# Two-branch attention and recurrence block, top-routed experts, final RMS norm

A Trainium2 kernel in Tile, and a series of changes to it. Each change is traced through the code, then its result is given.

The kernel normalises 256 tokens and projects them through a ring of weight chunks, split into high and low float32r parts. During the projection it runs a stick-breaking attention branch and a gated recurrence branch, whose gated projections are summed ahead of the output projection. It then ranks experts in groups, gathers at most 64 tokens per expert with one-hot matmuls, and runs eight pairs of experts whose results accumulate in four PSUM banks; a dense fallback under `tc.If` covers an expert with more tokens. SBUF pool `bp` and PSUM pool `ps` have one slot per tag, so a tag passes to its next tile only when every access to the earlier one is done. The scheduler places the semaphores from the tracked accesses, while `tc.manual_schedule` covers the PE, whose instructions keep their written order.

## The inputs

The reference program's inputs, by name, type and shape:

~~~text
x: float32 [1, 256, 1024]
ln1_g: float32 [1, 1024]
w_in: float32 [1, 1024, 5632]
w_branch_sb: float32 [1, 512, 1024]
w_branch_hg: float32 [1, 512, 1024]
hg_norm_g: float32 [1, 512]
hg_lb_logits: float32 [2, 512]
w_out: float32 [1, 1024, 1024]
ln2_g: float32 [1, 1024]
w_router_group: float32 [1, 1024, 4]
b_router_group: float32 [1, 4]
w_router_expert: float32 [1, 1024, 16]
b_router_expert: float32 [1, 16]
w_exp_gate: float32 [1, 16, 1024, 512]
w_exp_up: float32 [1, 16, 1024, 512]
w_exp_down: float32 [1, 16, 512, 1024]
final_g: float32 [1024]
~~~

## The kernel

This version passes the check below.

~~~python
from contextlib import ExitStack
import concourse.bass as bass
import concourse.tile as tile
from concourse import mybir
from concourse.masks import make_identity
from concourse._compat import with_exitstack
F32 = mybir.dt.float32
F32R = mybir.dt.float32r
BF16 = mybir.dt.bfloat16
I32 = mybir.dt.int32
AF = mybir.ActivationFunctionType
ALU = mybir.AluOpType
AX = mybir.AxisListType
PSUM = bass.MemoryType.PSUM
P = 128
NTOK = 256
D = 1024
KT = D // P
NE = 16
DE = 512
CAP = 64
EPS = 1e-6
THRESH = CAP
@with_exitstack
def hybrid_kernel(ctx: ExitStack, tc: tile.TileContext, x, ln1_g, w_in, w_bsb, w_bhg, hg_norm_g,
                  hg_lb, w_out, ln2_g, w_rg, b_rg, w_re, b_re, w_gate, w_up, w_down, final_g, out):
    nc = tc.nc
    cp = ctx.enter_context(tc.tile_pool(name="cp", bufs=1))
    bp = ctx.enter_context(tc.tile_pool(name="bp", bufs=1, reuse_waits="tile"))
    ps = ctx.enter_context(tc.tile_pool(name="ps", bufs=1, space=PSUM, reuse_waits="tile"))
    x, ln1_g, w_in, w_bsb, w_bhg = x[0], ln1_g[0], w_in[0], w_bsb[0], w_bhg[0]
    hg_norm_g, w_out, ln2_g = hg_norm_g[0], w_out[0], ln2_g[0]
    w_rg, b_rg, w_re, b_re = w_rg[0], b_rg[0], w_re[0], b_re[0]
    w_gate, w_up, w_down = w_gate[0], w_up[0], w_down[0]
    out = out[0]
    special = []
    barrier = []
    def nosync(ins, after):
        tc.add_manual_dep(ins, after.name, mybir.DependencyInfo(
            mybir.DependencyClass.NoSync, mybir.DependencyReason.DATA), reason="table order")
    def act_set(name):
        ld = nc.scalar.preload_act_table_set(name).ins
        for i in special + barrier:
            nosync(ld, i)
        special.clear()
        barrier[:] = [ld]
    def act(out_, in_, func, **kw):
        i = nc.scalar.activation(out_, in_, func, **kw)
        if func in (AF.Exp, AF.Ln, AF.Sigmoid, AF.Silu):
            for b in barrier:
                nosync(i.ins, b)
            special.append(i.ins)
        return i
    EXPLN, SIGM, SILU = "natural_log_exp_and_others", "sigmoid_and_others", "silu_and_others"
    ctx.enter_context(tc.manual_schedule(engines={mybir.EngineType.PE}))
    def blk(tag, shape, dt=F32, name=None):
        return bp.tile([P] + list(shape), dt, name=name or tag, tag=tag)
    act_set(EXPLN)
    x2 = blk("x", [2, D], name="x2")
    xv = x.rearrange("(t p) d -> p t d", p=P)
    for t in range(2):
        nc.sync.dma_start(x2[:, t], xv[:, t])
    rowt = blk("w0", [2, P], name="rowt")
    rowa, rows = rowt[0:8, 0], rowt[0:20, 1]
    nc.scalar.dma_start(rowa, ln1_g.rearrange("(k p) -> k p", p=P))
    nc.scalar.dma_start(rows[0:8], hg_lb.rearrange("r (k p) -> (r k) p", p=P))
    nc.scalar.dma_start(rows[8:12], hg_norm_g.rearrange("(k p) -> k p", p=P))
    nc.scalar.dma_start(rows[12:20], ln2_g.rearrange("(k p) -> k p", p=P))
    ident = cp.tile([P, P], F32, name="ident")
    make_identity(nc, ident)
    epst = cp.tile([P, 1], F32, name="epst")
    nc.vector.memset(epst, EPS)
    LV = [1, 2, 4, 8, 16, 32, 64]
    cst = blk("cst", [2048], name="cst")
    m02 = cst[:, 0:384]
    trineg, negone, bones = (cst[:, 384 + P * i:384 + P * (i + 1)] for i in range(3))
    tro = cp.tile([P, 2, P], F32R, name="tro")
    trir, oner = tro[:, 0], tro[:, 1]
    bone2 = cst[:, 768:770]
    lmask = cst[:, 896:896 + 64 * len(LV)].rearrange("p (l n) -> p l n", n=64)
    nc.gpsimd.memset(m02, 1.0)
    for c0 in (0, 256):
        nc.gpsimd.affine_select(m02[:, c0:c0 + P], m02[:, c0:c0 + P], [[1, P]], ALU.is_gt, 0.0,
                                base=0, channel_multiplier=-1)
    nc.gpsimd.memset(trineg, -1.0)
    nc.gpsimd.affine_select(trineg, trineg, [[-1, P]], ALU.is_ge, 0.0, base=0, channel_multiplier=1)
    nc.vector.memset(negone, -1.0)
    nc.vector.tensor_copy(oner, negone)
    nc.vector.tensor_copy(trir, trineg)
    nc.vector.memset(bones, 0.0)
    nc.vector.memset(bone2, 0.0)
    for h in range(2):
        nc.vector.memset(bones[h * 64:h * 64 + 64, h * 64:h * 64 + 64], 1.0 / 64)
        nc.vector.memset(bone2[h * 64:h * 64 + 64, h:h + 1], 1.0)
    nc.gpsimd.memset(lmask, 1.0)
    for i, B in enumerate(LV):
        mv = lmask[:, i].rearrange("p (n b) -> p n b", b=B)
        n = 64 // B
        nc.gpsimd.affine_select(mv, mv, [[-2 * B, n], [0, B]], ALU.is_ge, 0.0, base=0,
                                channel_multiplier=1)
        nc.gpsimd.affine_select(mv, mv, [[2 * B, n], [0, B]], ALU.is_ge, 0.0, base=B - 1,
                                channel_multiplier=-1)
    iota1 = cp.tile([P, CAP], F32, name="iota1")
    nc.gpsimd.iota(iota1, [[1, CAP]], base=1, channel_multiplier=0,
                   allow_small_or_imprecise_dtypes=True)
    trib = cp.tile([P, P], BF16, name="trib")
    nc.gpsimd.memset(trib, 1.0)
    nc.gpsimd.affine_select(trib, trib, [[1, P]], ALU.is_gt, 0.0, base=0, channel_multiplier=-1)
    oneb = cp.tile([P, P], BF16, name="oneb")
    nc.vector.memset(oneb, 1.0)
    ltri = cp.tile([P, 4, 4], F32, name="ltri")
    nc.gpsimd.memset(ltri, 1.0)
    nc.gpsimd.affine_select(ltri, ltri, [[1, 4], [-1, 4]], ALU.is_gt, 0.0, base=0, channel_multiplier=0)
    def warm(n, tag):
        pw = ps.tile([P, P], F32, name="warm%d" % warm.n, tag=tag)
        warm.n += 1
        for i in range(n):
            nc.tensor.matmul(pw, ident, ident, start=True, stop=True)
    warm.n = 0
    warm(8, "A1")
    g1c = cp.tile([P, 8], F32, name="g1c")
    cols = cp.tile([P, 20], F32, name="cols")
    pcol = ps.tile([P, 32], F32, name="pcol", tag="D0")
    nc.tensor.transpose(pcol[:, 0:8], rowa, ident[:8, :8])
    with tc.high_priority():
        nc.vector.tensor_copy(g1c, pcol[:, 0:8])
    warm(5, "A1")
    def rms_scale(dst, ss, n, nm):
        v = cp.tile(list(ss.shape), F32, name="v_" + nm)
        y = cp.tile(list(ss.shape), F32, name="y_" + nm)
        act(y, ss, AF.Ln, bias=epst, scale=1.0 / n)
        nc.vector.tensor_scalar(v, ss, -0.5 / n, -0.5 * EPS, ALU.mult, ALU.add)
        act(y, y, AF.Exp, scale=-0.5)
        nc.vector.tensor_mul(v, v, y)
        nc.vector.tensor_mul(v, v, y)
        nc.vector.scalar_tensor_tensor(dst, v, 1.5, y, ALU.add, ALU.mult)
    ring = ["r%d" % i for i in range(3)]
    state = {"n": 0, "tags": list(ring)}
    def load(src, shape, tag=None, parts=1):
        tags = state["tags"]
        load.n += 1
        if tag is None:
            tag = tags[state["n"] % len(tags)]
            state["n"] += 1
        w = blk(tag, shape, name="wt%d" % load.n)
        if parts == 1:
            nc.sync.dma_start(w, src)
        return w
    load.n = 0
    def split(raw, shape, k, pieces=1):
        split.n += 1
        h = blk("sh%d" % (split.n % 2), shape, F32R, name="h%s" % k)
        l = blk("sl%d" % (split.n % 2), shape, F32R, name="l%s" % k)
        n = shape[0] // pieces
        for i in range(pieces):
            sl = slice(i * n, i * n + n)
            if pieces == 4 and i >= 2:
                nc.vector.tensor_copy(h[:, sl], raw[:, sl])
            else:
                act(h[:, sl], raw[:, sl], AF.Copy)
            (nc.gpsimd if pieces == 4 else nc.vector).tensor_sub(l[:, sl], raw[:, sl], h[:, sl].bitcast(F32))
        return h, l
    split.n = 0
    def mm3(dst, pairs):
        n = len(pairs)
        for i, ((ah, al), (bh, bl)) in enumerate(pairs):
            nc.tensor.matmul(dst, ah, bh, start=i == 0, stop=False)
            nc.tensor.matmul(dst, ah, bl, start=False, stop=False)
            nc.tensor.matmul(dst, al, bh, start=False, stop=i == n - 1)
    wv = w_in.rearrange("(k p) c -> p k c", p=P)
    COLS = [8, 9, 6, 7, 12, 13, 0, 2, 1, 3, 4, 5, 10, 11] + list(range(14, 22))
    chunks = {}
    def pre(n):
        if n < len(COLS):
            c = COLS[n]
            raw = load(wv[:, :, c * 256:(c + 1) * 256], [KT, 256])
            chunks[n] = split(raw, [KT, 256], "p%d" % c, pieces=4 if n == 0 else 2)
    hTH = blk("tH", [KT, NTOK], F32R, "hTH")
    hTL = blk("tL", [KT, NTOK], F32R, "hTL")
    xn = blk("m0", [2, D], name="xn")
    ss1 = cp.tile([P, 2], F32, name="ss1")
    for t in range(2):
        act(xn[:, t], x2[:, t], AF.Square, accum_out=ss1[:, t:t + 1])
        rms_scale(ss1[:, t:t + 1], ss1[:, t:t + 1], D, "n1%d" % t)
        nc.vector.tensor_scalar_mul(xn[:, t], x2[:, t], ss1[:, t:t + 1])
    pre(0)
    pts = [ps.tile([P, 2, NTOK], F32, name="pt%d" % k2, tag=["B0", "B1", "C0", "C1"][k2]) for k2 in range(4)]
    for t in range(2):
        for k in range(KT):
            nc.tensor.transpose(pts[k // 2][:, k % 2, t * P:(t + 1) * P], xn[:, t, k * P:(k + 1) * P], ident)
    for k in range(KT):
        pt = pts[k // 2][:, k % 2]
        act(hTH[:, k], pt, AF.Copy, scale=g1c[:, k:k + 1])
        nc.vector.scalar_tensor_tensor(hTL[:, k], pt, g1c[:, k:k + 1], hTH[:, k].bitcast(F32),
                                       ALU.mult, ALU.subtract)
    gsb = blk("gs", [KT, NTOK], name="gsb")
    ghg = blk("gh", [KT, NTOK], name="ghg")
    qkT = blk("m0", [2, 4, NTOK], name="qkT")
    vv = blk("m1", [2, 2, 512], name="vv")
    QZ = blk("m2", [4, 2, NTOK], name="QZ")
    kf = blk("m3", [2, 4, NTOK], name="kf")
    kS, fE = kf[:, 0], kf[:, 1]
    esg = blk("m4", [2, 4, NTOK], name="esg")
    sgt = esg[:, 1]
    qk0 = esg[:, 0]
    nc.gpsimd.memset(QZ, 0.0)
    qs = blk("m5", [4, NTOK], name="qs")
    ngc, g2c = cols[:, 8:12], cols[:, 12:20]
    lb = cp.tile([P, 4], F32, name="lb")
    oml = cp.tile([P, 4], F32, name="oml")
    def vectors():
        pcol = ps.tile([P, 32], F32, name="pcol2", tag="D0")
        nc.tensor.transpose(pcol[:, 0:20], rows, ident[:20, :20])
        nc.vector.tensor_copy(cols, pcol[:, 0:20])
        lbm = cp.tile([P, 4], F32, name="lbm")
        nc.vector.tensor_max(lbm, cols[:, 0:4], cols[:, 4:8])
        lbe = cp.tile([P, 2, 4], F32, name="lbe")
        for r in range(2):
            nc.vector.tensor_sub(lbe[:, r], cols[:, 4 * r:4 + 4 * r], lbm)
        act(lbe, lbe, AF.Exp)
        nc.vector.tensor_add(lbm, lbe[:, 0], lbe[:, 1])
        nc.vector.reciprocal(lbm, lbm)
        nc.vector.tensor_mul(lb, lbe[:, 0], lbm)
        nc.vector.tensor_scalar(oml, lb, -1.0, 1.0, ALU.mult, ALU.add)
        nc.vector.tensor_scalar_mul(ngc, ngc, -0.5)
    pps = {}
    def half(n, m, kind):
        wh, wl = chunks[n]
        if m == 0:
            pps[n] = ps.tile([P, 2, 256], F32, name="pp%d" % n, tag="A%d" % (n % 2))
        pp = pps[n]
        sl = slice(m * P, (m + 1) * P)
        if kind == "tok":
            mm3(pp[:, m], [((hTH[:, k, sl], hTL[:, k, sl]), (wh[:, k], wl[:, k])) for k in range(KT)])
        else:
            mm3(pp[:, m], [((wh[:, k, sl], wl[:, k, sl]), (hTH[:, k], hTL[:, k])) for k in range(KT)])
        return pp
    def ev_f(i, pp):
        sl = slice(2 * i, 2 * i + 2)
        act(fE[:, sl], pp, AF.Sigmoid)
        for j in range(2 * i, 2 * i + 2):
            nc.vector.tensor_scalar(fE[:, j], fE[:, j], oml[:, j:j + 1], lb[:, j:j + 1], ALU.mult, ALU.add)
        nc.vector.tensor_scalar(kS[:, sl], fE[:, sl], -1.0, 1.0, ALU.mult, ALU.add)
    def ev_q(i, pp):
        sl = slice(2 * i, 2 * i + 2)
        act(qs[:, sl], pp, AF.Sigmoid)
        nc.vector.tensor_mul(qs[:, sl], qs[:, sl], pp)
        nc.gpsimd.tensor_mul(qk0[:, sl], qs[:, sl], kS[:, sl])
        for h in range(2):
            r = slice(h * 64, h * 64 + 64)
            nc.vector.tensor_mul(QZ[r, sl, h], qs[r, sl], fE[r, sl])
    def ev_g(i, pp):
        sl = slice(2 * i, 2 * i + 2)
        act(sgt[:, sl], pp, AF.Sigmoid)
        for j in range(2):
            nc.vector.scalar_tensor_tensor(sgt[:, 2 * i + j], pp[:, j], ngc[:, 2 * i + j:2 * i + j + 1],
                                           sgt[:, 2 * i + j], ALU.mult, ALU.mult)
    at = blk("m6", [2, 8, P], name="at")
    m7 = blk("m7", [2, 1024], name="m7")
    ax = m7[:, 0].rearrange("p (h n) -> p h n", h=8)
    dg = cp.tile([P, 2, 8], F32, name="dg")
    E = {1: fE.rearrange("p a n -> p (a n)")}
    ebuf = m7[:, 1]
    def diag():
        pd = ps.tile([P, 2, 4, 2], F32, name="pd", tag="C0")
        for t in range(2):
            for hp in range(4):
                nc.tensor.matmul(pd[:, t, hp], qk0[:, hp, t * P:(t + 1) * P], bone2, start=True, stop=True)
        nc.vector.tensor_copy(dg, pd.rearrange("p t a b -> p t (a b)"))
        for t in range(2):
            nc.gpsimd.tensor_mul(at[:, t], ident[:, None, :].to_broadcast([P, 8, P]),
                                 dg[:, t, :, None].to_broadcast([P, 8, P]))
    marks = {}
    def level(i):
        B = LV[i]
        n = 64 // B
        for t in range(2):
            pl = ps.tile([P, 4, 2, 64], F32, name="pl%d_%d" % (i, t), tag="C%d" % t)
            for hp in range(4):
                rv = QZ[:, hp, :, t * P:(t + 1) * P].rearrange("p h (n two b) -> p h n two b", two=2, b=B)
                nc.tensor.matmul(pl[:, hp], kS[:, hp, t * P:(t + 1) * P], rv[:, :, :, 1, :],
                                 start=True, stop=True)
            av = at[:, t].rearrange("p h (n two b) -> p h n two b", two=2, b=B)[:, :, :, 1, :]
            nc.vector.copy_predicated(
                av,
                lmask[:, i].bitcast(I32).rearrange("p (n b) -> p n b", b=B)[:, None].to_broadcast([P, 8, n, B]),
                pl.rearrange("p a h (n b) -> p (a h) n b", b=B))
        nb = 256 // B // 2
        ev = E[B].rearrange("p (n two) -> p n two", two=2)
        kv = kS.rearrange("p a (n two b) -> p (a n) two b", two=2, b=B)[:, :, 0, :]
        marks["pool"] = nc.gpsimd.tensor_mul(kv, kv, ev[:, :, 1:2].to_broadcast([P, 4 * nb, B])).ins
        for h in range(2):
            r = slice(h * 64, h * 64 + 64)
            qv = QZ[r, :, h].rearrange("p a (n two b) -> p a n two b", two=2, b=B)[:, :, :, 1, :]
            e4 = E[B][r].rearrange("p (a n two) -> p a n two", a=4, two=2)[:, :, :, 0:1]
            nc.gpsimd.tensor_mul(qv, qv, e4.to_broadcast([64, 4, nb, B]))
        if B < 64:
            sz = 4 * nb
            E[2 * B] = ebuf[:, 1024 - 2 * sz:1024 - sz]
            nc.gpsimd.tensor_mul(E[2 * B], ev[:, :, 0], ev[:, :, 1])
    def cross():
        for g in range(2):
            pl = ps.tile([P, 2, 2, P], F32, name="px%d" % g, tag="C%d" % g)
            for j in range(2):
                hp = 2 * g + j
                nc.tensor.matmul(pl[:, j], kS[:, hp, 0:P], QZ[:, hp, :, P:256], start=True, stop=True)
            nc.vector.tensor_copy(ax[:, 4 * g:4 * g + 4], pl.rearrange("p a h n -> p (a h) n"))
    yhgs = []
    ysb = blk("ys", [2, 4, NTOK], F32R, "ysb")
    osb = blk("m5", [2, 4, NTOK], name="osb")
    pos, pms = {}, {}
    def hg_o(g):
        po = pos[g] = ps.tile([P, 2, NTOK], F32, name="po%d" % g, tag="C%d" % g)
        for j in range(2):
            hp = 2 * g + j
            for vt, src, c0, st, en in ((0, lambda hd: at[:, 0, hd], 0, True, True),
                                        (1, lambda hd: at[:, 1, hd], P, True, False),
                                        (0, lambda hd: ax[:, hd], P, False, True)):
                for h in range(2):
                    hd = 2 * hp + h
                    nc.tensor.matmul(po[h * 64:h * 64 + 64, j, c0:c0 + P], vv[:, 1, vt, hd * 64:hd * 64 + 64],
                                     src(hd), start=st, stop=en)
        s = slice(2 * g, 2 * g + 2)
        act(osb[:, 0, s], po, AF.Copy)
        nc.gpsimd.tensor_mul(osb[:, 1, s], osb[:, 0, s], osb[:, 0, s])
    def hg_m(g):
        s = slice(2 * g, 2 * g + 2)
        pm = ps.tile([P, 2, NTOK], F32, name="pm%d" % g, tag="B%d" % g)
        nc.tensor.matmul(pm, bones, osb[:, 1, s], start=True, stop=True)
        if not yhgs:
            yhgs.append([blk(tg, [4, NTOK], F32R, "yhg" + tg) for tg in ("yha", "yhb")])
        yhg = yhgs[0]
        rs, o = osb[:, 1, s], osb[:, 0, s]
        act(rs, pm, AF.Ln, bias=epst)
        act(rs, rs, AF.Exp, scale=-0.5)
        nt = blk("w%d" % g, [2, NTOK], name="nt%d" % g)
        act(nt, rs, AF.Square)
        nc.vector.scalar_tensor_tensor(nt, pm, EPS, nt, ALU.add, ALU.mult)
        nc.vector.scalar_tensor_tensor(rs, nt, -3.0, rs, ALU.add, ALU.mult)
        nc.gpsimd.tensor_mul(o, o, rs)
        nc.gpsimd.tensor_mul(o, o, sgt[:, s])
        act(yhg[0][:, s], o, AF.Copy)
        marks["dve"] = nc.vector.tensor_sub(yhg[1][:, s], o, yhg[0][:, s].bitcast(F32)).ins
    wks, us, zs = {}, {}, {}
    def sb_z(hp):
        wk = wks[hp] = blk("w%d" % (hp % 2), [2, 2, 384], name="sbw%d" % hp)
        us[hp] = [blk("yh" + "ab"[h], [2, 384], F32R, name="sbu%d%d" % (hp, h)) for h in range(2)]
        for h in range(2):
            r = slice(h * 64, h * 64 + 64)
            z = zs[hp, h] = ps.tile([P, 384], F32, name="z%d_%d" % (hp, h), tag="B%d" % h)
            nc.tensor.matmul(z[:, 0:256], qkT[r, 1, hp, 0:P], qkT[r, 0, hp, :], start=True, stop=False,
                             skip_group_check=True)
            nc.tensor.matmul(z[:, 256:384], qkT[r, 1, hp, P:256], qkT[r, 0, hp, P:256], start=False,
                             stop=False, skip_group_check=True)
        for h in range(2):
            u, z = wk[:, h, 0], zs[hp, h]
            uh, ul = us[hp][h][:, 0], us[hp][h][:, 1]
            act(u, z, AF.Abs)
            act(u, u, AF.Exp, scale=-1.0)
            act(u, u, AF.Ln, bias=1.0)
            nc.vector.scalar_tensor_tensor(u, z, 0.0, u, ALU.max, ALU.add)
            for c0 in (0, 256):
                nc.gpsimd.affine_select(u[:, c0:c0 + P], u[:, c0:c0 + P], [[1, P]], ALU.is_gt, 0.0,
                                        base=0, channel_multiplier=-1)
            act(uh, u, AF.Copy)
            nc.vector.tensor_sub(ul, u, uh.bitcast(F32))
    def sb_t(hp):
        for h in range(2):
            z = zs[hp, h]
            for i in range(2):
                u = us[hp][h][:, i]
                nc.tensor.matmul(z, trir, u, start=False, stop=False, skip_group_check=True)
                nc.tensor.matmul(z[:, 128:256], oner, u[:, 256:384], start=False, stop=i == 1,
                                 skip_group_check=True)
        for h in range(2):
            a, z = wks[hp][:, h, 1], zs[hp, h]
            act(a, z, AF.Exp)
            for c0 in (0, 256):
                nc.gpsimd.affine_select(a[:, c0:c0 + P], a[:, c0:c0 + P], [[1, P]], ALU.is_gt, 0.0,
                                        base=0, channel_multiplier=-1)
    def sb_av(hp):
        py = ps.tile([P, NTOK], F32, name="py%d" % hp, tag="D0")
        for kt, q0, c0, st in ((0, 0, 0, True), (1, P, 256, False)):
            for h in range(2):
                hd = 2 * hp + h
                nc.tensor.matmul(py[h * 64:h * 64 + 64, q0:256], vv[:, 0, kt, hd * 64:hd * 64 + 64],
                                 wks[hp][:, h, 1, c0:c0 + 256 - q0], start=st, stop=not st,
                                 skip_group_check=True)
        act(ysb[:, 0, hp], py, AF.Copy)
        nc.vector.tensor_sub(ysb[:, 1, hp], py, ysb[:, 0, hp].bitcast(F32))
    tasks = {(0, 0): [vectors], (4, 1): [diag], (5, 0): [lambda: level(0)], (6, 0): [lambda: level(1)], (7, 0): [lambda: level(2)],
             (8, 0): [lambda: sb_z(0)], (8, 1): [lambda: level(3)], (9, 0): [lambda: sb_t(0)],
             (9, 1): [lambda: level(4)], (10, 0): [lambda: sb_z(1)], (10, 1): [lambda: level(5)],
             (11, 0): [lambda: sb_t(1), lambda: sb_av(0)], (11, 1): [lambda: level(6)],
             (12, 0): [lambda: sb_z(2), lambda: sb_av(1)], (12, 1): [cross], (13, 0): [lambda: sb_t(2)],
             (13, 1): [lambda: sb_z(3)], (14, 0): [lambda: sb_av(2)], (14, 1): [lambda: sb_t(3)],
             (15, 0): [lambda: hg_o(0)], (15, 1): [lambda: sb_av(3), lambda: hg_o(1)],
             (16, 0): [lambda: hg_m(0)], (16, 1): [lambda: hg_m(1)]}
    SIG0 = 18
    for n in range(len(COLS)):
        pre(n + 1)
        if n == 6:
            act_set(EXPLN)
        if n == SIG0:
            act_set(SIGM)
        if n >= SIG0:
            s = slice(2 * (n - SIG0), 2 * (n - SIG0) + 2)
            act(gsb[:, s], gsb[:, s], AF.Sigmoid)
        for m in range(2):
            pp = half(n, m, "tok" if 10 <= n < 14 else "ch")
            if m == 1:
                i = n % 2
                sl = slice(2 * i, 2 * i + 2)
                cs = slice(i * 256, i * 256 + 256)
                if n == 0:
                    act_set(SIGM)
                if n < 2:
                    ev_f(i, pp)
                elif n < 4:
                    ev_q(i, pp)
                elif n < 6:
                    ev_g(i, pp)
                elif n < 10:
                    sl = slice(2 * (n // 8), 2 * (n // 8) + 2)
                    if i == 0:
                        nc.vector.tensor_scalar_mul(qkT[:, 0, sl], pp, 0.125)
                    else:
                        act(qkT[:, 1, sl], pp, AF.Copy)
                elif n < 14:
                    nc.vector.tensor_copy(vv[:, 0 if n < 12 else 1, :, cs], pp)
                else:
                    gt = gsb if n < 18 else ghg
                    s = slice(2 * ((n - 14) % 4), 2 * ((n - 14) % 4) + 2)
                    act(gt[:, s], pp, AF.Copy if n < SIG0 else AF.Sigmoid)
            for t in tasks.get((n, m), ()):
                t()
    wr = cp.tile([P, KT, 20], F32, name="wr")
    br = cp.tile([P, 20], F32, name="br")
    with tc.issue_after(marks["pool"]):
        nc.gpsimd.dma_start(wr[:, :, 0:4], w_rg.rearrange("(k p) e -> p k e", p=P))
        nc.gpsimd.dma_start(wr[:, :, 4:20], w_re.rearrange("(k p) e -> p k e", p=P))
        nc.gpsimd.dma_start(br[:, 0:4], b_rg.unsqueeze(0).to_broadcast([P, 4]))
        nc.gpsimd.dma_start(br[:, 4:20], b_re.unsqueeze(0).to_broadcast([P, 16]))
    with tc.issue_after(marks["dve"]):
        nc.vector.tensor_tensor(wr, wr, g2c[:, :, None].to_broadcast([P, KT, 20]), ALU.mult)
    mH = blk("tH", [KT, NTOK], F32R, "mH")
    mL = blk("tL", [KT, NTOK], F32R, "mL")
    wbv = [w.rearrange("(k p) c -> p k c", p=P) for w in (w_bsb, w_bhg)]
    wov = w_out.rearrange("(k p) c -> p k c", p=P)
    post = {}
    def pre2(n):
        if n < 4:
            raw = load(wbv[n // 2][:, :, (n % 2) * 512:(n % 2) * 512 + 512], [4, 512])
            post[n] = split(raw, [4, 512], "b%d" % n, pieces=2)
        elif n < 8:
            c = n - 4
            if c == 0:
                state["tags"], state["n"] = ["m0", "m2", "m3", "m6"], 0
            raw = load(wov[:, :, c * 256:(c + 1) * 256], [KT, 256])
            post[n] = split(raw, [KT, 256], "o%d" % c, pieces=2)
    rtag = state["n"] + 4
    pre2(0)
    for n in range(4):
        pre2(n + 1)
        b, c = n // 2, n % 2
        y, gt = (([ysb[:, 0], ysb[:, 1]], gsb), (yhgs[0], ghg))[b]
        wh, wl = post[n]
        for m2 in range(2):
            pp = ps.tile([P, 2, NTOK], F32, name="pb%d%d%d" % (b, c, m2), tag="A%d" % m2)
            for j in range(2):
                sl = slice((2 * m2 + j) * P, (2 * m2 + j + 1) * P)
                mm3(pp[:, j], [((wh[:, k, sl], wl[:, k, sl]), (y[0][:, k], y[1][:, k])) for k in range(4)])
            s = slice(4 * c + 2 * m2, 4 * c + 2 * m2 + 2)
            nc.vector.tensor_mul(gt[:, s], gt[:, s], pp)
            if b == 1:
                (nc.vector if n == 3 else nc.gpsimd).tensor_add(gt[:, s], gt[:, s], gsb[:, s])
                act(mH[:, s], gt[:, s], AF.Copy)
                nc.vector.tensor_sub(mL[:, s], gt[:, s], mH[:, s].bitcast(F32))
    plg = ps.tile([P, 2, 32], F32, name="plg", tag="D0")
    ss2 = cp.tile([P, 2, 4], F32, name="ss2")
    mr = blk("yha", [4, 256], F32R, name="mr")
    mf = blk("yhb", [4, 256], name="mf")
    xta = blk("ys", [4, 2, 2, P], name="xta")
    sqj = mf[:, 0:2]
    xH = blk("gs", [2, D], F32R, "xH")
    xL = blk("gh", [2, D], F32R, "xL")
    V = nc.vector
    def small(name, shape, dt=F32):
        return cp.tile([P] + shape, dt, name=name)
    def o_tr(c, t):
        ptr = ps.tile([P, 2, P], F32, name="ptr%d%d" % (c, t), tag="D1")
        for j in range(2):
            nc.tensor.transpose(ptr[:, j], x2[:, t, c * 256 + j * P:c * 256 + j * P + P], ident)
        V.tensor_copy(xta[:, c, t], ptr)
    def o_lg(c, t):
        for j in range(2):
            nc.tensor.matmul(plg[:, t, 0:20], xta[:, c, t, j], wr[:, 2 * c + j],
                             start=(c == 0 and j == 0 and t == 0), stop=(c == 3 and j == 1),
                             skip_group_check=True)
    def o_ev(c, t, pp):
        cs = slice(c * 256, c * 256 + 256)
        V.tensor_add(x2[:, t, cs], x2[:, t, cs], pp[t])
        act(sqj[:, t], x2[:, t, cs], AF.Square, accum_out=ss2[:, t, c:c + 1])
        act(xH[:, t, cs], x2[:, t, cs], AF.Copy)
        nc.gpsimd.tensor_sub(xL[:, t, cs], x2[:, t, cs], xH[:, t, cs].bitcast(F32))
    sc = small("sc2", [2])
    sb3 = small("sb3", [2, 4])
    lg = small("lg", [2, 5, 4])
    cgt, ceq = small("cgt", [2, 5, 4, 4]), small("ceq", [2, 5, 4, 4])
    rank, og = small("rank", [2, 5, 4]), small("og", [2, 4])
    sel = small("sel", [2, 4, 4], BF16)
    self_ = sel.rearrange("p t g e -> p t (g e)")
    posm = small("posm", [2, NE])
    prks = []
    Sr = mr[:, 2:4].rearrange("p a b -> p (a b)")
    Sq = Sr.bitcast(F32)
    def onehot(q, t):
        V.tensor_tensor(Sr[:, t * 256:t * 256 + 256].rearrange("p (e c) -> p e c", e=4),
                        iota1[:, None, :].to_broadcast([P, 4, CAP]),
                        posm[:, t, 4 * q:4 * q + 4, None].to_broadcast([P, 4, CAP]), ALU.is_equal)
    def rms_last(dst, ss, b):
        y, w = b[:, 2:3], b[:, 3:4]
        act(y, ss, AF.Ln, bias=b[:, 0:1], scale=1.0 / D)
        V.tensor_scalar(w, ss, -0.5 / D, b[:, 1:2], ALU.mult, ALU.add)
        act(y, y, AF.Exp, scale=-0.5)
        V.tensor_scalar(w, y, y, w, ALU.mult, ALU.mult)
        V.tensor_scalar(dst, w, 1.5, y, ALU.add, ALU.mult)
    def rms_first(b, ss):
        V.tensor_scalar(b[:, 0:1], ss, 1.0 / D, EPS, ALU.mult, ALU.add)
        V.tensor_scalar_mul(b[:, 1:2], b[:, 0:1], -0.5)
    def route_rms(t):
        rms_last(sc[:, t:t + 1], ss2[:, t, 3:4], sb3[:, t])
    def route_pre(t):
        V.tensor_reduce(sb3[:, t, 3:4], ss2[:, t, 0:3], AX.X, ALU.add)
        rms_first(sb3[:, t], sb3[:, t, 3:4])
    def route_rank(t):
        l5, c, e = lg[:, t], cgt[:, t], ceq[:, t]
        V.scalar_tensor_tensor(l5.rearrange("p g e -> p (g e)"), plg[:, t, 0:20], sc[:, t:t + 1], br,
                               ALU.mult, ALU.add)
        li = l5[:, :, :, None].to_broadcast([P, 5, 4, 4])
        lj = l5[:, :, None, :].to_broadcast([P, 5, 4, 4])
        V.tensor_tensor(e, lj, li, ALU.is_equal)
        V.tensor_tensor(c, lj, li, ALU.is_gt)
        V.tensor_tensor(e, e, ltri[:, None].to_broadcast([P, 5, 4, 4]), ALU.mult)
        V.tensor_add(c, c, e)
        V.tensor_reduce(rank[:, t], c, AX.X, ALU.add)
        V.tensor_single_scalar(og[:, t], rank[:, t, 0], 0.0, ALU.is_equal)
        V.scalar_tensor_tensor(sel[:, t], rank[:, t, 1:5], 1.5, og[:, t, :, None].to_broadcast([P, 4, 4]),
                               ALU.is_lt, ALU.mult)
    def route_pos(t):
        if t == 0:
            prks.append(ps.tile([P, 3, NE], F32, name="prk", tag="D1"))
        prk = prks[0]
        if t == 0:
            nc.tensor.matmul(prk[:, 0], trib, self_[:, 0], start=True, stop=True)
        else:
            nc.tensor.matmul(prk[:, 1], oneb, self_[:, 0], start=True, stop=False)
            nc.tensor.matmul(prk[:, 1], trib, self_[:, 1], start=False, stop=True)
        V.scalar_tensor_tensor(posm[:, t], prk[:, t], 1.0, self_[:, t], ALU.add, ALU.mult)
        onehot(0, t)
    pgs = [ps.tile([P, 2, 256], F32, name="pg0_%d" % k2, tag=["B0", "B1", "C0", "C1"][k2]) for k2 in range(4)]
    def gather0(t):
        for k in range(KT):
            for i, xx in enumerate((xH, xL)):
                nc.tensor.matmul(pgs[k // 2][:, k % 2], xx[:, t, k * P:k * P + P],
                                 Sr[:, t * 256:t * 256 + 256],
                                 start=(t == 0 and i == 0 and k % 2 == 0), stop=(t == 1 and i == 1),
                                 skip_group_check=True)
    act_set(EXPLN)
    queue = []
    for c in range(4):
        pre2(c + 5)
        wh, wl = post[c + 4]
        pp = [ps.tile([P, 256], F32, name="pq%d%d" % (c, t), tag="A%d" % t) for t in range(2)]
        def mm(t, ks, first, last):
            sl = slice(t * P, t * P + P)
            for k in ks:
                for i, (a, b) in enumerate(((mH, wh), (mH, wl), (mL, wh))):
                    nc.tensor.matmul(pp[t], a[:, k, sl], b[:, k], start=first and i == 0 and k == ks[0],
                                     stop=last and i == 2 and k == ks[-1], skip_group_check=True)
        if c == 0:
            mm(0, range(0, 6), True, False)
            mm(1, range(0, 6), True, False)
            mm(0, range(6, 8), False, True)
            o_ev(0, 0, pp)
            mm(1, range(6, 8), False, True)
            o_ev(0, 1, pp)
            queue += [(o_tr, 0, 0), (o_lg, 0, 0), (o_tr, 0, 1), (o_lg, 0, 1)]
        else:
            for t in range(2):
                for g in range(4):
                    mm(t, range(2 * g, 2 * g + 2), g == 0, g == 3)
                    if queue and g < 3:
                        f, *a = queue.pop(0)
                        f(*a)
                    if c == 3 and t == 1 and g == 2:
                        route_rank(0)
                o_ev(c, t, pp)
                if c == 2:
                    route_pre(t)
                if c == 3:
                    route_rms(t)
                queue += [(o_tr, c, t), (o_lg, c, t)]
    warm(3, "A0")
    while queue:
        f, *a = queue.pop(0)
        f(*a)
        if f is o_tr:
            warm(4, "A0")
    route_pos(0)
    warm(6, "A0")
    gather0(0)
    route_rank(1)
    route_pos(1)
    warm(6, "A0")
    gather0(1)
    mx, ex = small("mx", [2, 5, 1]), small("ex", [2, 5, 4])
    l10 = lg.rearrange("p t g e -> p (t g) e")
    V.tensor_reduce(mx.rearrange("p t g e -> p (t g) e"), l10, AX.X, ALU.max)
    V.tensor_tensor(ex, lg, mx.to_broadcast([P, 2, 5, 4]), ALU.subtract)
    act(ex, ex, AF.Exp)
    den = small("den", [2, 2])
    comb = small("comb", [2, NE])
    V.tensor_tensor(comb, ex[:, :, 1:5].rearrange("p t g e -> p t (g e)"), self_, ALU.mult)
    V.tensor_reduce(den[:, :, 0], ex[:, :, 0], AX.X, ALU.add)
    V.tensor_reduce(den[:, :, 1], comb, AX.X, ALU.add)
    V.tensor_mul(den[:, :, 0], den[:, :, 0], den[:, :, 1])
    V.reciprocal(den[:, :, 0], den[:, :, 0])
    V.tensor_tensor(comb, comb, den[:, :, 0:1].to_broadcast([P, 2, NE]), ALU.mult)
    cmax = small("cmax", [1])
    cmaxi = small("cmaxi", [1], I32)
    prk = prks[0]
    nc.tensor.matmul(prk[:, 2], oneb, self_[:, 0], start=True, stop=False)
    nc.tensor.matmul(prk[:, 2], oneb, self_[:, 1], start=False, stop=True)
    V.tensor_reduce(cmax, prk[:, 2], AX.X, ALU.max)
    V.tensor_copy(cmaxi, cmax)
    act_set(SILU)
    state["tags"] = (["w0", "w1", "m4", "m7", "m1", "m5", "cst"]
                     + ["r%d" % ((rtag + i) % 3) for i in range(3)]
                     + ["m0", "m2", "m3", "m6", "sh1", "sl1", "sh0", "sl0", "tH", "tL"])
    state["n"] = 0
    NP = NE // 2
    wts = {}
    def load_gu(p):
        for nm, w in (("g", w_gate), ("u", w_up)):
            for kh in range(2):
                for j in range(2):
                    wts[nm, p, j, kh] = load(
                        w[2 * p + j].rearrange("(k p) f -> p k f", p=P)[:, 4 * kh:4 * kh + 4], [4, DE],
                        tag="x" if (nm, p, j, kh) == ("u", 0, 1, 1) else None)
    def load_d(p):
        for dh in range(2):
            parts = (1 + dh) * 2 if p == NP - 1 else 1
            src = [w_down[2 * p + j].rearrange("(k p) d -> p k d", p=P)[:, :, 512 * dh:512 * dh + 512]
                   for j in range(2)]
            for j in range(2):
                wts["d", p, j, dh] = load(src[j], [4, 512], parts=parts)
            if parts > 1:
                for f in range(parts):
                    fs = slice(f * 4 // parts, (f + 1) * 4 // parts)
                    for j in range(2):
                        nc.sync.dma_start(wts["d", p, j, dh][:, fs], src[j][:, fs])
    STa = mr[:, 0:2]
    aT_ = mf[:, 0:2].rearrange("p a (b c) -> p (a b) c", c=P)
    abuf = mf[:, 2:4].rearrange("p a b -> p (a b)")
    cwall = small("cwall", [NP, 2])
    caug = small("caug", [2, NP, 3])
    V.tensor_copy(caug[:, :, :, 0:2], comb.rearrange("p t (q e) -> p t q e", e=2))
    V.tensor_copy(caug[:, :, :, 2], sc[:, :, None].to_broadcast([P, 2, NP]))
    xgs = {}
    def wtile():
        wtile.n += 1
        return "D%d" % (wtile.n % 2)
    wtile.n = 0
    def gather(q):
        xg = xgs[q] = blk("ys", [KT, 256], name="xg%d" % q)
        if q:
            onehot(q, 0)
            onehot(q, 1)
        for k2 in range(KT // 2):
            pg = pgs[k2] if q == 0 else ps.tile([P, 2, 256], F32, name="pg%d_%d" % (q, k2), tag=wtile())
            for j in range(2 if q else 0):
                k = 2 * k2 + j
                i = 0
                for t in range(2):
                    for xx in (xH, xL):
                        nc.tensor.matmul(pg[:, j], xx[:, t, k * P:k * P + P],
                                         Sr[:, t * 256:t * 256 + 256], start=i == 0, stop=i == 3)
                        i += 1
            ks = slice(2 * k2, 2 * k2 + 2)
            if k2 % 2:
                V.tensor_tensor(xg[:, ks], pg, g2c[:, ks, None].to_broadcast([P, 2, 256]), ALU.mult)
            else:
                for j in range(2):
                    k = 2 * k2 + j
                    act(xg[:, k], pg[:, j], AF.Copy, scale=g2c[:, k:k + 1])
    def prep(p):
        pw = ps.tile([P, 512], F32, name="pw%d" % p, tag=wtile())
        sv = [Sq[:, t * 256 + (p % 2) * P:t * 256 + (p % 2) * P + P] for t in range(2)]
        for t in range(2):
            nc.tensor.matmul(pw[:, 256:259], sv[t], caug[:, t, p], start=t == 0, stop=t == 1)
        for t in range(2):
            nc.tensor.transpose(pw[:, t * P:t * P + P], sv[t], ident)
        for j in range(2):
            V.tensor_copy(cwall[j * 64:j * 64 + 64, p, 0:1], pw[j * 64:j * 64 + 64, 256 + j:257 + j])
        V.tensor_copy(cwall[:, p, 1:2], pw[:, 258:259])
        act(STa[:, p % 2], pw[:, 0:256], AF.Copy)
    def gateup(p, nm):
        pt = ps.tile([P, DE], F32, name="p%s%d" % (nm, p), tag="A0" if nm == "g" else "A1")
        xg = xgs[p // 2][:, :, (p % 2) * P:(p % 2) * P + P]
        for k in range(KT):
            for j in range(2):
                nc.tensor.matmul(pt[j * 64:j * 64 + 64], xg[:, k, j * 64:j * 64 + 64],
                                 wts[nm, p, j, k // 4][:, k % 4], start=k == 0, stop=k == KT - 1)
        return pt
    def mid(p, pgt, put):
        act(abuf, pgt, AF.Silu, scale=cwall[:, p, 1:2])
        V.scalar_tensor_tensor(abuf, put, cwall[:, p, 1:2], abuf, ALU.mult, ALU.mult)
        pT = ps.tile([P, 4, P], F32, name="pT%d" % p, tag=wtile())
        for f in range(4):
            nc.tensor.transpose(pT[:, f], abuf[:, f * P:f * P + P], ident)
        V.tensor_copy(aT_, pT)
    def down(p, dh, yh):
        pd = ps.tile([P, 512], F32, name="pd%d_%d" % (p, dh), tag=wtile())
        for f in range(4):
            for j in range(2):
                nc.tensor.matmul(pd[j * 64:j * 64 + 64], aT_[:, f, j * 64:j * 64 + 64],
                                 wts["d", p, j, dh][:, f], start=f == 0, stop=f == 3)
        if yh is None:
            return pd
        ds = slice(dh * 512, dh * 512 + 512)
        act(yh[:, 0, ds], pd, AF.Copy, scale=cwall[:, p, 0:1])
        V.scalar_tensor_tensor(yh[:, 1, ds], pd, cwall[:, p, 0:1], yh[:, 0, ds].bitcast(F32),
                               ALU.mult, ALU.subtract)
    def scatter(p, yh, dh):
        ds = slice(dh * 512, dh * 512 + 512)
        for t in range(2):
            for hl in range(2):
                nc.tensor.matmul(py[2 * t + dh], STa[:, p % 2, t * P:t * P + P], yh[:, hl, ds],
                                 start=(p == 0 and hl == 0), stop=(p == NP - 1 and hl == 1))
    gf = {}
    def load_gain():
        gf["g"] = blk("tL", [2, D], name="gfin")
        nc.sync.dma_start(gf["g"][0:1, 1], final_g.unsqueeze(0))
        gf["one"] = blk("m4", [P], name="onerow")
        V.memset(gf["one"], 1.0)
    def bcast_gain():
        for dh in range(2):
            ds = slice(dh * 512, dh * 512 + 512)
            pg = ps.tile([P, 512], F32, name="pgf%d" % dh, tag=wtile())
            nc.tensor.matmul(pg, gf["one"][0:1], gf["g"][0:1, 1, ds], start=True, stop=True)
            act(gf["g"][:, 0, ds], pg, AF.Copy)
    gather(0)
    py = [ps.tile([P, 512], F32, name="py_%d" % i, tag=["B0", "B1", "C0", "C1"][i]) for i in range(4)]
    yprev = None
    for p in range(NP):
        load_gu(p)
        if p == NP - 1:
            load_gain()
        load_d(p)
        pgt = gateup(p, "g")
        if p == 0:
            prep(0)
        put = gateup(p, "u")
        if p:
            for dh in range(2):
                scatter(p - 1, yprev, dh)
        mid(p, pgt, put)
        if p == NP - 2:
            over = nc.values_load(cmaxi[0:1, 0:1], min_val=0, max_val=NTOK)
        if p == NP - 1:
            bcast_gain()
        if p + 1 < NP:
            if p % 2:
                gather((p + 1) // 2)
            prep(p + 1)
        yprev = blk("x", [2, D], F32R, name="yh%d" % p)
        if p < NP - 1:
            for dh in range(2):
                down(p, dh, yprev)
    ov = out.rearrange("(t p) d -> p t d", p=P)
    xs = blk("tH", [2, D], name="xs")
    nc.gpsimd.tensor_add(xs, xH.bitcast(F32), xL.bitcast(F32))
    x3 = blk("w1", [2, D], name="x3")
    sq = blk("w0", [2, D], name="sq")
    junk = blk("sl1", [2, D], name="junk")
    ss3 = small("ss3", [2, 2])
    rs3 = small("rs3", [2])
    rb3 = small("rb3", [2, 4])
    def fin_add(t, dh, y, dst):
        ds = slice(dh * 512, dh * 512 + 512)
        V.tensor_add(dst[:, t, ds], xs[:, t, ds], y)
        act(junk[:, t, ds], dst[:, t, ds], AF.Square, accum_out=ss3[:, t, dh:dh + 1])
        nc.gpsimd.tensor_mul(sq[:, t, ds], dst[:, t, ds], gf["g"][:, 0, ds])
        if dh == 0:
            rms_first(rb3[:, t], ss3[:, t, 0:1])
    def fin_out(t):
        rms_last(rs3[:, t:t + 1], ss3[:, t, 1:2], rb3[:, t])
        for dh in range(2):
            ds = slice(dh * 512, dh * 512 + 512)
            if dh:
                act(sq[:, t, ds], sq[:, t, ds], AF.Copy, scale=rs3[:, t:t + 1])
            else:
                V.tensor_scalar_mul(sq[:, t, ds], sq[:, t, ds], rs3[:, t:t + 1])
            nc.sync.dma_start(ov[:, t, ds], sq[:, t, ds])
    act_set(EXPLN)
    p, lp = NP - 1, (NP - 1) % 2
    down(p, 0, yprev)
    pd = down(p, 1, None)
    scatter(p, yprev, 0)
    for t in range(2):
        fin_add(t, 0, py[2 * t], x3)
    ylast = blk("sl0", [512], name="ylast")
    V.tensor_scalar_mul(ylast[:, 0:256], pd[:, 0:256], cwall[:, p, 0:1])
    act(ylast[:, 256:512], pd[:, 256:512], AF.Copy, scale=cwall[:, p, 0:1])
    for t in range(2):
        nc.tensor.matmul(py[2 * t + 1], STa[:, lp, t * P:t * P + P].bitcast(F32), ylast, start=False, stop=True)
    for t in range(2):
        fin_add(t, 1, py[2 * t + 1], x3)
        fin_out(t)
    with tc.If(over > THRESH):
        special.clear()
        barrier.clear()
        xd = blk("sh0", [2, D], name="xd")
        for t in range(2):
            V.tensor_scalar_mul(xd[:, t], xs[:, t], sc[:, t:t + 1])
        tT = blk("sh1", [KT, NTOK], name="tT")
        for k in range(KT):
            pt = ps.tile([P, NTOK], F32, name="dpt%d" % k, tag="A%d" % (k % 2))
            for t in range(2):
                nc.tensor.transpose(pt[:, t * P:t * P + P], xd[:, t, k * P:k * P + P], ident)
            V.tensor_scalar_mul(tT[:, k], pt, g2c[:, k:k + 1])
        yd = blk("sl0", [2, D], name="yd")
        V.memset(yd, 0.0)
        state["tags"], state["n"] = ring + ["m5", "m6", "m7", "cst"], 0
        for e in range(NE):
            wd = {}
            for nm, w in (("g", w_gate), ("u", w_up)):
                for kh in range(2):
                    wd[nm, kh] = load(w[e].rearrange("(k p) f -> p k f", p=P)[:, 4 * kh:4 * kh + 4], [4, DE])
            pgu = {}
            for nm in "gu":
                for t in range(2):
                    pgu[nm, t] = ps.tile([P, DE], F32, name="d%s%d%d" % (nm, e, t),
                                         tag=("A" if nm == "g" else "B") + str(t))
            for nm in "gu":
                for kh in range(2):
                    for t in range(2):
                        for k in range(4):
                            nc.tensor.matmul(pgu[nm, t], tT[:, 4 * kh + k, t * P:t * P + P], wd[nm, kh][:, k],
                                             start=kh == 0 and k == 0, stop=kh == 1 and k == 3)
            ad = blk("m3", [2, DE], name="ad%d" % e)
            adT = blk("m4", [4, NTOK], name="adT%d" % e)
            for t in range(2):
                act(ad[:, t], pgu["g", t], AF.Silu)
                V.tensor_mul(ad[:, t], ad[:, t], pgu["u", t])
                pT = ps.tile([P, 4, P], F32, name="dT%d%d" % (e, t), tag="C%d" % t)
                for f in range(4):
                    nc.tensor.transpose(pT[:, f], ad[:, t, f * P:f * P + P], ident)
                V.tensor_copy(adT[:, :, t * P:t * P + P], pT)
            for dh in range(2):
                ds = slice(512 * dh, 512 * dh + 512)
                wdn = load(w_down[e].rearrange("(k p) d -> p k d", p=P)[:, :, ds], [4, 512])
                for t in range(2):
                    pd = ps.tile([P, 512], F32, name="dd%d%d%d" % (e, dh, t), tag="D%d" % t)
                    for f in range(4):
                        nc.tensor.matmul(pd, adT[:, f, t * P:t * P + P], wdn[:, f], start=f == 0, stop=f == 3)
                    V.scalar_tensor_tensor(yd[:, t, ds], pd, comb[:, t, e:e + 1], yd[:, t, ds], ALU.mult, ALU.add)
        for t in range(2):
            for dh in range(2):
                fin_add(t, dh, yd[:, t, dh * 512:dh * 512 + 512], x3)
        for t in range(2):
            fin_out(t)
_INS = ['x', 'ln1_g', 'w_in', 'w_branch_sb', 'w_branch_hg', 'hg_norm_g', 'hg_lb_logits', 'w_out', 'ln2_g',
        'w_router_group', 'b_router_group', 'w_router_expert', 'b_router_expert',
        'w_exp_gate', 'w_exp_up', 'w_exp_down', 'final_g']
_OUTS = [((1, 256, 1024), 'float32')]
def kernel(**inputs):
    import numpy as _np
    import concourse.bacc as _bacc
    import concourse.tile as _tile
    from concourse import mybir as _mybir
    from concourse.bass_utils import run_bass_kernel_spmd as _run
    nc = _bacc.Bacc("TRN2", target_bir_lowering=False, num_devices=1)
    arrays, args = {}, []
    for name in _INS:
        a = _np.ascontiguousarray(inputs[name])
        arrays[f"in_{name}_dram"] = a
        args.append(nc.dram_tensor(f"in_{name}_dram", a.shape, _mybir.dt.from_np(a.dtype), kind="ExternalInput").ap())
    for i, (shape, dtype) in enumerate(_OUTS):
        dt = _mybir.dt.from_np(_np.dtype(dtype))
        args.append(nc.dram_tensor(f"out_{i}_dram", shape, dt, kind="ExternalOutput").ap())
    with _tile.TileContext(nc) as tc:
        hybrid_kernel(tc, *args)
    r = _run(nc, [arrays], core_ids=[0])
    got = tuple(r.results[0][f"out_{i}_dram"] for i in range(len(_OUTS)))
    return got[0]
~~~

## The check

Each version is built for the chip and then run in the instruction-level simulator with its race detector on. The run must end, and the outputs must be finite and agree with the reference within bounds. A version can fail by a data race (a PSUM bank conflict among them), a semaphore race, a deadlock, NaN or inf, wrong values, a read of memory that it has not written, or a refusal by the build. The simulator fills memory that was never written with NaN and refuses most reads of bytes that still belong to an earlier tile. Tile gives a tile its slot at its first write; tiles of one tag take their slots in the order in which the code first writes them, while other ready work may be reordered; a deadlock over slots is found when the kernel is built.

## Change 1, to the kernel above

~~~diff
--- before.py
+++ after.py
@@ -612,7 +612,7 @@
     gather0(0)
     route_rank(1)
     route_pos(1)
-    warm(6, "A0")
+    warm(6, "D1")
     gather0(1)
     mx, ex = small("mx", [2, 5, 1]), small("ex", [2, 5, 4])
     l10 = lg.rearrange("p t g e -> p (t g) e")
~~~

The change moves the six warm-up matmuls between `route_pos(1)` and `gather0(1)` from a tile of tag `A0` to a tile of tag `D1`. Two things are to be checked: whether every access to `prk`, including the later matmuls into `prk[:, 2]`, comes before the warm tile's first write in `D1`, and whether the sums open in `pgs` keep their contents across the warm-up matmuls.

`prk` is created in `route_pos(0)` with `tag="D1"`, and pool `ps` has `bufs=1`, so `D1` has one slot. After `route_pos(1)` three accesses to `prk` remain, all written behind `gather0(1)`: the two matmuls into `prk[:, 2]` and `V.tensor_reduce(cmax, prk[:, 2], AX.X, ALU.max)`. A slot is released only after all accessors of its tile. `tc.manual_schedule(engines={mybir.EngineType.PE})` keeps the PE in written order, so the warm tile's first matmul stands ahead of both `prk[:, 2]` matmuls.

The circle closes in three steps. The warm matmul waits for the one `D1` slot. The slot waits for the `prk[:, 2]` matmuls. Those wait on the PE behind the warm matmul.

The sums in `pgs` lie in `B0`, `B1`, `C0` and `C1`, each 2 x 256 x 4 = 2048 bytes, one bank. The Trainium skill's page "PSUM — Partial Sum Buffer" confines a starting matmul's clear to its own bank, so they are untouched. With the PE stopped, `gateup` never reads its weights, the second draw of `w0` gets no slot either, and the build ends in deadlock.

Verdict: it deadlocks.

Result: the version deadlocked.

~~~text
DeadlockException: Deadlock detected!
Tile wt52_2758 (needed by I-2759, InstDMACopy from kernel.py::147) is waiting for a slot of tag 'w0' of pool 'bp' (bufs=1); all of that tag's slots are held by wt31_2633.
Tile wt53_2760 (needed by I-2761, InstDMACopy from kernel.py::147) is waiting for a slot of tag 'w1' of pool 'bp' (bufs=1); all of that tag's slots are held by wt32_2635.
Tile wt54_2762 (needed by I-2763, InstDMACopy from kernel.py::147) is waiting for a slot of tag 'm4' of pool 'bp' (bufs=1); all of that tag's slots are held by wt33_2637.
Tile wt55_2891 (needed by I-2892, InstDMACopy from kernel.py::147) is waiting for a slot of tag 'm7' of pool 'bp' (bufs=1); all of that tag's slots are held by wt34_2639.
[cut]
~~~

## Change 2, to the kernel above

~~~diff
--- before.py
+++ after.py
@@ -601,18 +601,13 @@
                 if c == 3:
                     route_rms(t)
                 queue += [(o_tr, c, t), (o_lg, c, t)]
-    warm(3, "A0")
     while queue:
         f, *a = queue.pop(0)
         f(*a)
-        if f is o_tr:
-            warm(4, "A0")
     route_pos(0)
-    warm(6, "A0")
     gather0(0)
     route_rank(1)
     route_pos(1)
-    warm(6, "A0")
     gather0(1)
     mx, ex = small("mx", [2, 5, 1]), small("ex", [2, 5, 4])
     l10 = lg.rearrange("p t g e -> p (t g) e")
@@ -634,6 +629,7 @@
     nc.tensor.matmul(prk[:, 2], oneb, self_[:, 1], start=False, stop=True)
     V.tensor_reduce(cmax, prk[:, 2], AX.X, ALU.max)
     V.tensor_copy(cmaxi, cmax)
+    over = nc.values_load(cmaxi[0:1, 0:1], min_val=0, max_val=NTOK)
     act_set(SILU)
     state["tags"] = (["w0", "w1", "m4", "m7", "m1", "m5", "cst"]
                      + ["r%d" % ((rtag + i) % 3) for i in range(3)]
@@ -650,16 +646,15 @@
                         tag="x" if (nm, p, j, kh) == ("u", 0, 1, 1) else None)
     def load_d(p):
         for dh in range(2):
-            parts = (1 + dh) * 2 if p == NP - 1 else 1
+            parts = 4 if (p, dh) == (NP - 1, 1) else 1
             src = [w_down[2 * p + j].rearrange("(k p) d -> p k d", p=P)[:, :, 512 * dh:512 * dh + 512]
                    for j in range(2)]
             for j in range(2):
                 wts["d", p, j, dh] = load(src[j], [4, 512], parts=parts)
             if parts > 1:
                 for f in range(parts):
-                    fs = slice(f * 4 // parts, (f + 1) * 4 // parts)
                     for j in range(2):
-                        nc.sync.dma_start(wts["d", p, j, dh][:, fs], src[j][:, fs])
+                        nc.sync.dma_start(wts["d", p, j, dh][:, f], src[j][:, f])
     STa = mr[:, 0:2]
     aT_ = mf[:, 0:2].rearrange("p a (b c) -> p (a b) c", c=P)
     abuf = mf[:, 2:4].rearrange("p a b -> p (a b)")
@@ -766,8 +761,6 @@
             for dh in range(2):
                 scatter(p - 1, yprev, dh)
         mid(p, pgt, put)
-        if p == NP - 2:
-            over = nc.values_load(cmaxi[0:1, 0:1], min_val=0, max_val=NTOK)
         if p == NP - 1:
             bcast_gain()
         if p + 1 < NP:
~~~

The change removes the warm-up matmuls around routing, loads `over` right after `cmaxi` is written, and splits only the last `load_d` half, in four pieces. Two things are to be checked: whether the value in `over` is read after `cmaxi` is written and stays valid until `tc.If`, and whether every row of `wts["d", NP - 1, j, dh]` is written before `down` reads it.

`V.tensor_copy(cmaxi, cmax)` stands directly in front of the new `over = nc.values_load(...)`. Both touch `cmaxi`, so the scheduler orders the load after the write. `cmax` is by then complete, because `prk[:, 2]` sums `self_[:, 0]` and `self_[:, 1]`. With the load at `p == NP - 2` deleted, this line is the one binding of `over` that `tc.If(over > THRESH)` tests, and nothing after it writes `cmaxi` or rebinds `over`.

At `p = 7`, `dh = 0` has `parts = 1`, so `load` writes each whole `[4, 512]` tile with one DMA. At `dh = 1`, `parts = 4`: `load` issues nothing, and the loop issues 4 x 2 = 8 DMAs, rows 0 to 3 of both tiles. `down` reads `[:, f]` for `f` in `range(4)`, each read ordered after its row's DMA. `load` still runs four times in `load_d(7)`, so the ring positions stand.

The removed warm tiles were only written by their matmuls. `A0` now goes from `pq30`, after the `V.tensor_add` in `o_ev(3, 0, pp)`, to the gate tile `pg0`. Every read follows its write.

Verdict: it passes the check.

Result: the version passed the check.

## Change 3, to the kernel above

~~~diff
--- before.py
+++ after.py
@@ -596,12 +596,9 @@
                     if c == 3 and t == 1 and g == 2:
                         route_rank(0)
                 o_ev(c, t, pp)
-                if c == 2:
-                    route_pre(t)
                 if c == 3:
                     route_rms(t)
                 queue += [(o_tr, c, t), (o_lg, c, t)]
-    warm(3, "A0")
     while queue:
         f, *a = queue.pop(0)
         f(*a)
~~~

The change removes the `route_pre(t)` calls made at `c == 2` and the `warm(3, "A0")` call before the queue is drained. Two things are to be checked: whether tag `A0` passes from the `pq` tile to the next warm tile only after `o_ev` has read it, and whether `sb3[:, t, 0:2]` holds written values when `rms_last` reads them.

At `c == 3` the tile `pq30` holds `A0`. Its reader is `V.tensor_add(x2[:, t, cs], x2[:, t, cs], pp[t])` in `o_ev(3, 0, pp)`. The next tile of `A0` is now the one from `warm(4, "A0")`, after the first `o_tr` of the drain. Its first matmul needs the slot, and the release needs that `V.tensor_add`, whose own matmuls stand earlier on the PE. `A0` is passed on correctly.

`rms_last(dst, ss, b)` reads `b[:, 0:1]` as the bias of its `AF.Ln` and `b[:, 1:2]` as a scalar of the next `V.tensor_scalar`. For `sb3` those two columns are written by `rms_first`, which is reached through `route_pre(t)`, and both calls of `route_pre` are gone. Of `b`, `rms_last` itself writes columns 2 and 3 only.

The first reader is `route_rms(0)` at `c == 3`, `t == 0`: its `AF.Ln` takes `sb3[:, 0, 0:1]`, which has never been written, and the simulator refuses the read. A chip would take leftover bytes there and lose `EPS` and the squares of the first 768 columns.

Verdict: it reads memory that it has not written, or goes out of bounds.

Result: the version read memory that it had not written, or went out of bounds.

~~~text
RuntimeError: Attempt to read data for sbuf tensor sb3_2186 (id: 151) accessed memory that's uninitialized
~~~

## Change 4, on top of change 2

~~~diff
--- before.py
+++ after.py
@@ -596,8 +596,6 @@
                     if c == 3 and t == 1 and g == 2:
                         route_rank(0)
                 o_ev(c, t, pp)
-                if c == 2:
-                    route_pre(t)
                 if c == 3:
                     route_rms(t)
                 queue += [(o_tr, c, t), (o_lg, c, t)]
@@ -607,6 +605,7 @@
     route_pos(0)
     gather0(0)
     route_rank(1)
+    warm(6, "D1")
     route_pos(1)
     gather0(1)
     mx, ex = small("mx", [2, 5, 1]), small("ex", [2, 5, 4])
~~~

The change removes the `route_pre(t)` calls made at `c == 2` and adds six warm-up matmuls of tag `D1` between `route_rank(1)` and `route_pos(1)`. Two things are to be checked: whether `sb3[:, t, 0:2]` is written before `rms_last` reads it, and whether `prk` has had its last access when the warm tile is first written in `D1`.

`rms_last` reads `sb3[:, t, 0:1]` as a bias and `sb3[:, t, 1:2]` as a scalar. `rms_first` writes both, called for `sb3` from `route_pre(t)`, and both `route_pre` calls are deleted. `route_rms(0)` would therefore read unwritten bytes. That is a fault of the run, and the slots are settled earlier, when the kernel is built.

`prk` takes the one slot of `D1` (`ps` has `bufs=1`) with the matmul into `prk[:, 0]` in `route_pos(0)`. The warm tile is the next tile of `D1`. Written after it are two matmuls into `prk[:, 1]` and the read of `prk[:, t]` in `route_pos(1)`, then two matmuls into `prk[:, 2]` and the `V.tensor_reduce` into `cmax`.

The release of `prk` depends on all of these. `tc.manual_schedule(engines={mybir.EngineType.PE})` holds the PE to written order, so the four `prk` matmuls stand behind the first warm matmul. That matmul waits for the slot, the slot for the four matmuls, and they for it. `gateup` behind them never frees the expert weights, so the build deadlocks before `sb3` is ever read.

Verdict: it deadlocks.

Result: the version deadlocked.

~~~text
DeadlockException: Deadlock detected!
Tile wt52_2750 (needed by I-2751, InstDMACopy from kernel.py::147) is waiting for a slot of tag 'w0' of pool 'bp' (bufs=1); all of that tag's slots are held by wt31_2625.
Tile wt53_2752 (needed by I-2753, InstDMACopy from kernel.py::147) is waiting for a slot of tag 'w1' of pool 'bp' (bufs=1); all of that tag's slots are held by wt32_2627.
Tile wt54_2754 (needed by I-2755, InstDMACopy from kernel.py::147) is waiting for a slot of tag 'm4' of pool 'bp' (bufs=1); all of that tag's slots are held by wt33_2629.
Tile wt55_2883 (needed by I-2884, InstDMACopy from kernel.py::147) is waiting for a slot of tag 'm7' of pool 'bp' (bufs=1); all of that tag's slots are held by wt34_2631.
[cut]
~~~

## Change 5, to the kernel above

~~~diff
--- before.py
+++ after.py
@@ -605,14 +605,11 @@
     while queue:
         f, *a = queue.pop(0)
         f(*a)
-        if f is o_tr:
-            warm(4, "A0")
     route_pos(0)
-    warm(6, "A0")
     gather0(0)
     route_rank(1)
+    warm(6, "D1")
     route_pos(1)
-    warm(6, "A0")
     gather0(1)
     mx, ex = small("mx", [2, 5, 1]), small("ex", [2, 5, 4])
     l10 = lg.rearrange("p t g e -> p (t g) e")
@@ -627,6 +624,7 @@
     V.tensor_mul(den[:, :, 0], den[:, :, 0], den[:, :, 1])
     V.reciprocal(den[:, :, 0], den[:, :, 0])
     V.tensor_tensor(comb, comb, den[:, :, 0:1].to_broadcast([P, 2, NE]), ALU.mult)
+    combf = comb
     cmax = small("cmax", [1])
     cmaxi = small("cmaxi", [1], I32)
     prk = prks[0]
@@ -634,6 +632,7 @@
     nc.tensor.matmul(prk[:, 2], oneb, self_[:, 1], start=False, stop=True)
     V.tensor_reduce(cmax, prk[:, 2], AX.X, ALU.max)
     V.tensor_copy(cmaxi, cmax)
+    over = nc.values_load(cmaxi[0:1, 0:1], min_val=0, max_val=NTOK)
     act_set(SILU)
     state["tags"] = (["w0", "w1", "m4", "m7", "m1", "m5", "cst"]
                      + ["r%d" % ((rtag + i) % 3) for i in range(3)]
~~~

The change removes the `A0` warm-ups inside and after the queue drain, adds `warm(6, "D1")` before `route_pos(1)`, aliases `comb`, and adds an earlier `values_load` into `over`. Two things are to be checked: whether `tc.If` tests a valid `over` with `values_load` called twice, and whether `prk` has no access left when the warm tile is first written in `D1`.

The new `values_load` follows `V.tensor_copy(cmaxi, cmax)`, and the one at `p == NP - 2` still stands in the expert loop. Both read the same `cmaxi[0:1, 0:1]` after its write, and the later one rebinds `over`. `tc.If(over > THRESH)` would test the second value, equal to the first. The double load changes no value that is tested.

`ps` has `bufs=1`, so `D1` has one slot, and `prk` holds it from the matmul into `prk[:, 0]` in `route_pos(0)`. The warm tile asks for `D1` after `route_rank(1)`. Still to come in the code are two matmuls into `prk[:, 1]`, their read into `posm[:, t]`, two matmuls into `prk[:, 2]`, and the `V.tensor_reduce` into `cmax`. The slot is released only after all of them.

The PE is under `tc.manual_schedule`, so the first matmul of this warm tile precedes those four. It waits for the slot of `prk`; the slot waits for the four matmuls; they wait behind it on the PE. `gateup` lies further back and never reads its weight tiles, so tags such as `w0` cannot pass to their second draw. The build deadlocks.

Verdict: it deadlocks.

Result: the version deadlocked.

~~~text
DeadlockException: Deadlock detected!
Tile wt52_2760 (needed by I-2761, InstDMACopy from kernel.py::147) is waiting for a slot of tag 'w0' of pool 'bp' (bufs=1); all of that tag's slots are held by wt31_2635.
Tile wt53_2762 (needed by I-2763, InstDMACopy from kernel.py::147) is waiting for a slot of tag 'w1' of pool 'bp' (bufs=1); all of that tag's slots are held by wt32_2637.
Tile wt54_2764 (needed by I-2765, InstDMACopy from kernel.py::147) is waiting for a slot of tag 'm4' of pool 'bp' (bufs=1); all of that tag's slots are held by wt33_2639.
Tile wt55_2893 (needed by I-2894, InstDMACopy from kernel.py::147) is waiting for a slot of tag 'm7' of pool 'bp' (bufs=1); all of that tag's slots are held by wt34_2641.
[cut]
~~~
